# A change to a kernel

A Trainium2 kernel in raw Bass. Each change is traced through the code before it is run; then its result is given, and at the end why.

## The inputs

From the reference program:

~~~python
D_MODEL = 2048
BATCH = 1
SEQ = 256
DEPTH = 2
N_MIXERS = 2
N_A_LAYERS = (DEPTH + 1) // 2
N_B_LAYERS = DEPTH // 2
SWA_HEADS = 32
SWA_KV_HEADS = 4
SWA_HEAD_DIM = D_MODEL // SWA_HEADS
SWA_GROUP = SWA_HEADS // SWA_KV_HEADS
SWA_WINDOW = 128
SWA_BLOCK = SWA_WINDOW
SWA_QKV_COLS = (SWA_HEADS + 2 * SWA_KV_HEADS) * SWA_HEAD_DIM
DIFF_HEADS = 16
DIFF_HEAD_DIM = D_MODEL // (2 * DIFF_HEADS)
DIFF_V_DIM = 2 * DIFF_HEAD_DIM
Q_BLOCK = 128
MEM_LEN = 256
X_HEADS = 4
X_HEAD_DIM = 128
X_WIDTH = X_HEADS * X_HEAD_DIM
D_FF = 5632
CONV_WIDTH = 3
RMS_EPS = 1e-6
NEG_INF = -1e30
kernel_name = "hybrid_swa_sink_diffattn_memxattn_convffn"
_drawn_inputs = setup_inputs
def setup_inputs(seed: int = 0) -> dict:
    key = jax.random.key(seed)
    ks = iter(jax.random.split(key, 32))
    f32 = jnp.float32
    def normal(shape, scale):
        return jax.random.normal(next(ks), shape, f32) * scale
    def gain(shape):
        return 1.0 + normal(shape, 0.02)
    out_scale = (2.0 * DEPTH) ** -0.5
    return {
        "x": normal((BATCH, SEQ, D_MODEL), 1.0),
        "mem": normal((BATCH, MEM_LEN, D_MODEL), 1.0),
        "norm_mix": gain((DEPTH, D_MODEL)),
        "norm_cross": gain((DEPTH, D_MODEL)),
        "norm_mem": gain((DEPTH, D_MODEL)),
        "norm_ffn": gain((DEPTH, D_MODEL)),
        "norm_final": gain((D_MODEL,)),
        "swa_w_qkv": normal((N_A_LAYERS, D_MODEL, SWA_QKV_COLS), D_MODEL ** -0.5),
        "swa_w_o": normal((N_A_LAYERS, SWA_HEADS * SWA_HEAD_DIM, D_MODEL), (SWA_HEADS * SWA_HEAD_DIM) ** -0.5 * out_scale),
        "swa_sinks": normal((N_A_LAYERS, SWA_HEADS), 0.5),
        "diff_w_qkv": normal((N_B_LAYERS, D_MODEL, 3 * D_MODEL), D_MODEL ** -0.5),
        "diff_w_o": normal((N_B_LAYERS, DIFF_HEADS * DIFF_V_DIM, D_MODEL), (DIFF_HEADS * DIFF_V_DIM) ** -0.5 * out_scale),
        "diff_lambda_q1": normal((N_B_LAYERS, DIFF_HEAD_DIM), 0.1),
        "diff_lambda_k1": normal((N_B_LAYERS, DIFF_HEAD_DIM), 0.1),
        "diff_lambda_q2": normal((N_B_LAYERS, DIFF_HEAD_DIM), 0.1),
        "diff_lambda_k2": normal((N_B_LAYERS, DIFF_HEAD_DIM), 0.1),
        "diff_subln": gain((N_B_LAYERS, DIFF_V_DIM)),
        "x_w_q": normal((DEPTH, D_MODEL, X_WIDTH), D_MODEL ** -0.5),
        "x_w_kv": normal((DEPTH, D_MODEL, 2 * X_WIDTH), D_MODEL ** -0.5),
        "x_w_o": normal((DEPTH, X_WIDTH, D_MODEL), X_WIDTH ** -0.5 * out_scale),
        "ffn_w_up": normal((DEPTH, D_MODEL, 2 * D_FF), D_MODEL ** -0.5),
        "ffn_conv_w": normal((DEPTH, CONV_WIDTH, 2 * D_FF), CONV_WIDTH ** -0.5),
        "ffn_conv_b": normal((DEPTH, 2 * D_FF), 0.02),
        "ffn_w_down": normal((DEPTH, D_FF, D_MODEL), D_FF ** -0.5 * out_scale),
    }
def setup_inputs(seed=0):
    import zlib
    import numpy as np
    out = dict(_drawn_inputs(seed))
    spreads = {}
    factors = {'norm_mix': 4.917,
     'norm_cross': 8.0,
     'norm_mem': 8.0,
     'norm_ffn': 4.617,
     'norm_final': 2.787,
     'swa_sinks': 3.119,
     'diff_lambda_q2': 8.0,
     'diff_subln': 8.0,
     'ffn_conv_b': 4.715}
    for name, (base, spread) in spreads.items():
        noise = np.random.default_rng([zlib.crc32(name.encode()), seed]).standard_normal(out[name].shape)
        drawn = base * np.exp(spread * noise) if base else spread * noise
        out[name] = __import__('jax').numpy.asarray(drawn.astype(out[name].dtype))
    for name, factor in factors.items():
        out[name] = (out[name] * factor).astype(out[name].dtype)
    return out
~~~

## The kernel

This version passes the check below. Parts that the changes do not touch are left out, as marked.

~~~python
import math
from contextlib import ExitStack
import concourse.bass as bass
from concourse import mybir
F32 = mybir.dt.float32
F32R = mybir.dt.float32r
ALU = mybir.AluOpType
ACT = mybir.ActivationFunctionType
AX_X = mybir.AxisListType.X
P = 128
D_MODEL = 2048
SEQ = 256
MEM_LEN = 256
DEPTH = 2
CH = D_MODEL // P
KQ = CH // 4
TB = SEQ // P
# ... lines 18 to 24 left out
FF_CH = D_FF // P
FF_STEPS = FF_CH // 4
# ... lines 27 to 29 left out
SLOTS = 4
# ... lines 31 to 33 left out
B_X = [B_SWA + 5 + 4, None]
B_FF = [B_X[0] + 2, None]
B_DIFF = B_FF[0] + 3 * FF_STEPS
B_X[1] = B_DIFF + 12 + 4
B_FF[1] = B_X[1] + 2
UNITS = 4 * (B_FF[1] + 3 * FF_STEPS)
X_MEM = [0, 1]
X_MIX, X_CROSS, X_FFN = [2, 5], [3, 6], [4, 7]
R_MEM, R_MIX, R_CROSS, R_FFN, R_FINAL = 0, [1, 4], [2, 5], [3, 6], 7
G_MIX, G_CROSS, G_MEM, G_FFN = [0, 16], [32, 48], [64, 80], [96, 112]
G_FINAL = 128
def trunk(nc, x, mem, norm_mix, norm_cross, norm_mem, norm_ffn, norm_final,
# ... lines 46 to 49 left out
    with ExitStack() as ctx:
        def sb(name, shape, dt=F32):
            return ctx.enter_context(nc.sbuf_tensor(name, shape, dt))
        def sem(name):
            return ctx.enter_context(nc.semaphore(name))
        raw = sb("raw", [P, SLOTS, 4, 512])
        whi = sb("whi", [P, SLOTS, 4, 512], F32R)
        wlo = sb("wlo", [P, SLOTS, 4, 512], F32R)
        h = sb("h", [P, CH, SEQ])
# ... lines 59 to 66 stand in the diff
        rstd = sb("rstd", [P, 2, SEQ])
        rcol = sb("rcol", [P, 2, TB])
        ident = sb("ident", [P, P])
        ones = sb("ones", [P, P])
        dist_swa = sb("dist_swa", [P, 3 * P])
        dist_diff = sb("dist_diff", [P, 3 * P])
        gains = sb("gains", [P, 144])
        conv = sb("conv", [P, DEPTH, 4, 2 * FF_CH])
        cs = sb("cs", [P, 2, 4, 4])
        slopes = sb("slopes", [P, 12])
        sinks = sb("sinks", [P, SWA_HEADS])
        sinkg = sb("sinkg", [P, SWA_GROUP])
        subln = sb("subln", [P, 1])
        lamv = sb("lamv", [P, 4, DIFF_DIM])
        lams = sb("lams", [P, 4])
        warm = sb("warm", [P, R_FINAL + 1, 2])
        nlam = sb("nlam", [P, 1])
        stat = sb("stat", [P, 2, 5, 4])
# ... lines 85 to 91 left out
        last_ohi, last_olo = xhi[:, CH - 4:CH], xlo[:, CH - 4:CH]
# ... lines 93 to 100 left out
        pair = [ctx.enter_context(nc.psum_tensor(f"pair{i}", [P, 1024], F32)) for i in range(4)]
        PA, PB, PC, PD = pair
        GATE_BANKS = [p[:, 512 * i:512 * i + 512] for p in (PA, PB) for i in range(2)]
        UP_BANKS = [p[:, 512 * i:512 * i + 512] for p in (PC, PD) for i in range(2)]
        pt_ps, pv_ps = PD[:, 0:512], PD[:, 512:768]
        cross_s = [PC[:, 0:512], PC[:, 512:1024], PB[:, 0:512], PB[:, 512:1024]]
# ... lines 107 to 116 left out
        lo_ready = sem("lo_ready")
        units_used = sem("units_used")
# ... lines 119 to 140 left out
        stored = sem("stored")
        class Sems:
            def __init__(self, phase, names):
                self.of = {n: sem(f"{phase}_{n}") for n in names.split()}
            def __getitem__(self, name):
                return self.of[name]
        MIXER = ("q_evac k_evac group_ready h_added scores biased maxed negmax exped summed recips "
                 "p_ready pT pT_evac pv o_evac o_hi o_lo ")
        swa = Sems("swa", MIXER)
# ... lines 150 to 156 stand in the diff
        def hi_unit(act, b4, j):
            if isinstance(b4, int) and 4 * b4 + j >= UNITS:
                return
            s = j % SLOTS
            act.wait_ge(raw_landed[s], b4 * 16 + 16 * (j // 4 + 1))
            if not (isinstance(b4, int) and 4 * b4 + j < SLOTS):
                act.wait_ge(units_used, b4 * 4 + j - SLOTS + 1)
            act.activation(whi[:, s], raw[:, s], ACT.Copy).then_inc(hi_ready, 1)
        def lo_unit(dve, b4, j):
# ... lines 166 to 169 left out
            dve.tensor_tensor(wlo[:, s], raw[:, s], whi[:, s].bitcast(F32), ALU.subtract)\
               .then_inc(lo_ready, 1)
        def x_hi_quarter(act, src, col, cg):
            for c in range(4 * cg, 4 * cg + 4):
                ins = act.activation(xhi[:, c], src[:, c], ACT.Copy, scale=gain(col + c))
            ins.then_inc(x_hi, 1)
        def x_lo_quarter(dve, n, src, col, cg):
            dve.wait_ge(x_hi, 4 * n + cg + 1)
            for c in range(4 * cg, 4 * cg + 4):
                ins = dve.scalar_tensor_tensor(out=xlo[:, c], in0=src[:, c], scalar=gain(col + c),
                                               in1=xhi[:, c].bitcast(F32), op0=ALU.mult,
                                               op1=ALU.subtract)
            ins.then_inc(x_lo, 1)
        def squares(r, cg):
            own = [ckv[:, 0, i] for i in range(2)] if r == R_FINAL else \
                [work[:, i].rearrange("p c t -> p (c t)") for i in range(2)]
            return [ssum, sq, sq, sq][cg] if r < 2 else [ssum, sq, *own][cg]
        def square_quarter(act, r, src, cg):
            if cg >= 2 and r < 2:
                act.wait_ge(sq_added, 3 * r + cg - 1)
            part = src[:, 4 * cg:4 * cg + 4].rearrange("p c t -> p (c t)")
            act.activation(squares(r, cg), part, ACT.Square).then_inc(sq_ready, 1)
        def add_quarter(dve, r, cg):
# ... lines 193 to 195 left out
            dve.tensor_tensor(ssum, ssum, squares(r, cg), ALU.add).then_inc(sq_added, 1)
        def fold_sums(dve, r):
            dve.wait_ge(sq_added, 3 * r + 3)
            dve.tensor_tensor(ssum[:, 0:512], ssum[:, 0:512], ssum[:, 512:1024], ALU.add)\
               .then_inc(folded, 1)
            dve.wait_ge(folded, 2 * r + 1)
            dve.tensor_tensor(ssum[:, 0:256], ssum[:, 0:256], ssum[:, 256:512], ALU.add)\
# ... lines 203 to 207 left out
        def rstd_first(dve, r):
            dve.wait_ge(ssq_ready, r + 1)
            dve.tensor_scalar(ssum[:, 0:256], PC[:, 512:768], 1.0 / D_MODEL, EPS, ALU.mult, ALU.add)\
# ... lines 211 to 217 left out
        OUT_PAIR = [PA, PB, PD, PC]
        COLS = {R_MEM: 1, R_MIX[0]: 2, R_MIX[1]: 3}
# ... lines 220 to 229 left out
        def triple(pe, dst, ahi, alo, bhi, blo, start, stop):
            pe.matmul(dst, ahi, bhi, start=start, stop=False, skip_group_check=True)
            pe.matmul(dst, ahi, blo, start=False, stop=False, skip_group_check=True)
            return pe.matmul(dst, alo, bhi, start=False, stop=stop, skip_group_check=True)
        def proj_unit(pe, b4, j, dst, ahi, alo, kq, first, last, cols=4):
            s = j % SLOTS
            pe.wait_ge(lo_ready, b4 * 4 + j + 1)
            for m in range(cols):
                for k in range(4):
                    w = slice(m * P, (m + 1) * P)
                    ins = triple(pe, dst[:, m * SEQ:(m + 1) * SEQ], whi[:, s, k, w], wlo[:, s, k, w],
# ... lines 241 to 247 stand in the diff
                if m == 2 and added is not None:
# ... lines 249 to 258 stand in the diff
            pe.wait_ge(lo_ready, b4 * 4 + j + 1)
            for m in range(4):
                w = slice(m * P, (m + 1) * P)
                ins = triple(pe, dst[:, m * SEQ:(m + 1) * SEQ], whi[:, s, k, w], wlo[:, s, k, w],
                             ahi[:, k], alo[:, k], start=m % 2 == 0 and k == 0, stop=k == 3)
            return ins
        def token_unit(pe, b4, j, dst, kq, first, last, c0=0, n=512):
            s = j % SLOTS
            pe.wait_ge(lo_ready, b4 * 4 + j + 1)
            for b in range(TB):
                t = slice(b * P, (b + 1) * P)
                for k in range(4):
                    ins = triple(pe, dst[:, b * n:(b + 1) * n], xhi[:, 4 * kq + k, t],
                                 xlo[:, 4 * kq + k, t], whi[:, s, k, c0:c0 + n], wlo[:, s, k, c0:c0 + n],
                                 start=first and k == 0 and (b == 0 or n == 512), stop=last and k == 3)
            return ins
        def scaled_by_rstd(dve, dst, src, r, factor=1.0):
            n = src.shape[1] // SEQ
            v = src.rearrange("p (c t) -> p c t", c=n)
            return dve.scalar_tensor_tensor(
                out=dst, in0=v, scalar=factor,
                in1=rstd[:, r:r + 1].broadcast_to([P, n, SEQ]), op0=ALU.mult, op1=ALU.mult)
        def add_to_h(dve, src, nb):
            part = h[:, 4 * nb:4 * nb + 4].rearrange("p c t -> p (c t)")
            return dve.tensor_tensor(part, part, src, ALU.add)
# ... lines 284 to 294 left out
        def _(sp):
# ... lines 296 to 309 left out
            for l in range(DEPTH):
                w = by_rows(x_w_kv[l])
                for nb in range(2):
                    for kq in range(KQ):
                        load(B_MEM + 2 * l + nb, kq, w[:, 4 * kq:4 * kq + 4, 512 * nb:512 * nb + 512])
            def column_block(b4, w, nb, j0=0, step=1):
                for kq in range(KQ):
                    load(b4, j0 + step * kq, w[:, 4 * kq:4 * kq + 4, 512 * nb:512 * nb + 512])
# ... lines 318 to 334 left out
            def cross_and_ffn(l):
# ... lines 336 to 339 left out
                column_block(B_FF[l], wu, 0)
                column_block(B_FF[l] + 1, wu, FF_STEPS)
                with sp.Fori(1, FF_STEPS) as i:
# ... lines 343 to 345 left out
                    b4 = i * 3 + (B_FF[l] - 1)
                    for kq in range(KQ):
                        load(b4, kq, wu[:, 4 * kq:4 * kq + 4, bass.ds(gcol, 512)])
                    for kq in range(KQ):
# ... lines 350 to 352 left out
                for nb in range(4):
                    load(B_FF[l] + 3 * FF_STEPS - 1, nb, wd[:, FF_CH - 4:FF_CH, 512 * nb:512 * nb + 512])
# ... lines 355 to 359 left out
            with sp.Fori(1, 3) as g:
# ... lines 361 to 372 left out
                for i, col in enumerate((kcol, vcol)):
                    for kq in range(KQ):
# ... lines 375 to 407 left out
        def _(pe):
# ... lines 409 to 412 left out
            def turn_tokens(i, cg, dst):
# ... lines 414 to 416 left out
                for c in range(4):
                    for b in range(TB):
                        ins = pe.transpose(dst[:, c * SEQ + b * P:c * SEQ + (b + 1) * P],
                                           raw[:, 2 * i + b, cg, c * P:(c + 1) * P], ident[:])
                ins.then_inc(turned, 1)
            for cg in range(4):
                turn_tokens(0, cg, pair[cg])
            for cg in range(3):
                pe.wait_ge(mem_copied, cg + 2)
                turn_tokens(1, cg, pair[cg + 1])
            pe.wait_ge(x_copied, 1)
            turn_tokens(1, 3, PB)
# ... lines 429 to 441 left out
            for l in range(DEPTH):
                if l == 1:
                    pe.wait_ge(mem_kv, 1)
                for kq in range(KQ):
                    pe.wait_ge(x_lo, 4 * X_MEM[l] + kq + 1)
                    ins = proj_unit(pe, B_MEM + 2 * l, kq, PA, xhi, xlo, kq, kq == 0, kq == 3)
                    ins.then_inc(units_used, 1)
# ... lines 449 to 455 left out
                for kq in range(KQ):
                    ins = token_unit(pe, B_MEM + 2 * l + 1, kq, PB, kq, kq == 0, kq == 3)
                    ins.then_inc(units_used, 1)
# ... lines 459 to 461 left out
            for kq in range(KQ):
                pe.wait_ge(x_lo, 4 * X_MIX[0] + kq + 1)
# ... lines 464 to 466 left out
                token_unit(pe, B_SWA, kq, PD[:, 512:1024], kq, kq == 0, kq == 3, c0=256, n=256)\
                    .then_inc(units_used, 1)
            pe.wait_ge(rcol_ready, 1)
            ssq_matmul(pe, R_MIX[0])
            for kq in range(KQ):
                ins = proj_unit(pe, B_SWA + 1, kq, PA, xhi, xlo, kq, kq == 0, kq == 3)
                ins.then_inc(units_used, 1)
                if kq == 1:
                    turn_rstd(pe, R_MIX[0])
# ... lines 476 to 505 left out
            def o_unit(s, g, b4, j, nb, with_q):
                if nb == 0:
                    pe.wait_ge(s["o_lo"], g)
                    if s is swa:
# ... lines 510 to 512 left out
                elif with_q:
                    pe.wait_ge(s["h_added"], g * 4 - 4 + nb)
                elif nb >= 2:
                    pe.wait_ge(s["h_added"], g * 4 - 5 + nb)
                proj_unit(pe, b4, j, PB if with_q else pair[nb % 2], ohi, olo, 0, True, True)\
                    .then_inc(units_used, 1)
            def swa_group(g, with_q, with_o):
# ... lines 520 to 522 left out
                for j in range(8):
                    swa_scores(g, j)
                    if j % 2 == (0 if with_o else 1) and with_q:
                        if j < 2:
                            pe.wait_ge(swa["q_evac"], g * 2 + 2)
                        proj_unit(pe, b4, j if with_o else j // 2, PA, xhi, xlo, j // 2, j < 2, j >= 6)\
                            .then_inc(units_used, 1)
# ... lines 530 to 543 left out
            def last_part(s, b4, nb, k):
                pe.wait_ge(s["o_lo"], GROUPS + k // 2)
                if k == 0:
                    pe.wait_ge(s["h_added"], 11 + nb)
                ins = proj_part(pe, b4, nb, pair[nb], last_ohi, last_olo, k)
                if k == 3:
                    ins.then_inc(units_used, 1)
            def last_blocks(s, b4):
                for nb, k in ((0, 2), (1, 2), (0, 3), (1, 3)):
                    last_part(s, b4, nb, k)
                for nb in (2, 3):
                    proj_unit(pe, b4, nb, pair[nb], last_ohi, last_olo, 0, True, True)\
                        .then_inc(units_used, 1)
# ... lines 557 to 566 left out
            def cross(l):
                s = crs[l]
                prev = (swa, dif)[l]
                def cross_scores(j):
                    pe.wait_ge(s["q_evac"], j // 2 + 1)
                    if j == 0:
                        pe.wait_ge(prev["h_added"], 16)
# ... lines 574 to 590 left out
                def o_part(nb, k):
# ... lines 592 to 594 left out
                    ins = proj_part(pe, B_X[l] + 1, nb, pair[nb], ohi, olo, k)
                    if k == X_HEADS - 1:
                        ins.then_inc(units_used, 1)
                for kq in range(KQ - 1):
                    pe.wait_ge(x_lo, 4 * X_CROSS[l] + kq + 1)
                    if kq == 0:
                        pe.wait_ge(prev["h_added"], 13)
                    proj_unit(pe, B_X[l], kq, PA, xhi, xlo, kq, kq == 0, False)\
                        .then_inc(units_used, 1)
                pe.wait_ge(x_lo, 4 * X_CROSS[l] + KQ)
                ssq_matmul(pe, R_CROSS[l])
                pe.wait_ge(lo_ready, B_X[l] * 4 + KQ)
                for m in range(X_HEADS):
                    w = slice(m * P, (m + 1) * P)
                    for k in range(4):
                        ins = triple(pe, PA[:, m * SEQ:(m + 1) * SEQ], whi[:, KQ - 1, k, w],
                                     wlo[:, KQ - 1, k, w], xhi[:, 4 * KQ - 4 + k], xlo[:, 4 * KQ - 4 + k],
# ... lines 612 to 614 left out
                    if m == 3:
                        ins.then_inc(units_used, 1)
# ... lines 617 to 629 left out
                o_part(0, 1)
                o_part(1, 0)
                cross_pv(3)
                for nb, k in ((1, 1), (0, 2), (1, 2), (0, 3), (1, 3)):
                    o_part(nb, k)
                for nb in (2, 3):
                    proj_unit(pe, B_X[l] + 1, nb, pair[nb], ohi, olo, 0, True, True)\
                        .then_inc(units_used, 1)
            def mlp(l):
# ... lines 639 to 670 stand in the diff
                step(1, B_FF[l] + 2, False)
# ... lines 672 to 679 stand in the diff
                for kq in range(KQ):
                    if first_of_all:
                        pe.wait_ge(x_lo, 4 * X_MIX[1] + kq + 1)
                    if which == 2:
                        ins = token_unit(pe, b4, j0 + kq, PD, kq, kq == 0, kq == 3)
                    else:
                        ins = proj_unit(pe, b4, j0 + kq, pair[which], xhi, xlo, kq, kq == 0, kq == 3)
                    ins.then_inc(units_used, 1)
            diff_block(B_DIFF, 0, 0, True)
            pe.wait_ge(ffn[0]["h_added"], 4 * FF_STEPS)
            ssq_matmul(pe, R_MIX[1])
            diff_block(B_DIFF + 1, 0, 1)
            turn_rstd(pe, R_MIX[1])
            diff_block(B_DIFF + 2, 0, 2)
            def diff_scores(g, j):
                if j == 0:
                    pe.wait_ge(dif["q_evac"], g + 1)
                    pe.wait_ge(dif["k_evac"], g + 1)
                    if not isinstance(g, int) or g >= 1:
# ... lines 699 to 727 left out
            def key_value_blocks(g, b4, j0, behind):
                for kq in range(KQ):
                    proj_unit(pe, b4, j0 + kq, PB, xhi, xlo, kq, kq == 0, kq == 3)\
                        .then_inc(units_used, 1)
# ... lines 732 to 742 left out
                for kq in range(KQ):
                    token_unit(pe, b4, j0 + 4 + kq, PD, kq, kq == 0, kq == 3).then_inc(units_used, 1)
            for j in range(DIFF_GROUP):
                diff_scores(0, j)
                proj_unit(pe, B_DIFF + 3, j, PA, xhi, xlo, j, j == 0, j == 3).then_inc(units_used, 1)
# ... lines 748 to 752 left out
            with pe.Fori(1, 3) as g:
                b4 = g * 4 + (B_DIFF + 2)
                for j in range(DIFF_GROUP):
# ... lines 756 to 758 left out
                    proj_unit(pe, b4, 2 * j, PA, xhi, xlo, j, j == 0, j == 3).then_inc(units_used, 1)
# ... lines 760 to 764 left out
                pe.wait_ge(dif["h_added"], g * 4)
# ... lines 766 to 783 left out
            half_norm_sums(0)
            o_unit(dif, 3, b4, 3, 3, False)
            diff_turn(3, 3)
            diff_pv(3, 3)
            half_norm_sums(1)
            last_part(dif, B_DIFF + 15, 0, 0)
            last_part(dif, B_DIFF + 15, 1, 0)
            last_part(dif, B_DIFF + 15, 0, 1)
            last_part(dif, B_DIFF + 15, 1, 1)
            last_blocks(dif, B_DIFF + 15)
            cross(1)
            mlp(1)
            for cg in range(4):
                if cg == 2:
                    pe.wait_ge(ffn[1]["h_added"], 4 * FF_STEPS)
                if cg == 3:
                    pe.wait_ge(sq_added, 3 * R_FINAL + 2)
                    pe.wait_ge(sq_ready, 4 * R_FINAL + 4)
                    for b in range(TB):
                        for i, part in enumerate((ssum, squares(R_FINAL, 3))):
                            for c in range(4):
                                t = c * SEQ + b * P
                                ins = pe.matmul(PC[:, b:b + 1], part[:, t:t + P], ones[:, 0:1],
                                                start=i == 0 and c == 0, stop=i == 1 and c == 3)
                    ins.then_inc(ssq_ready, 1)
                    pe.wait_ge(var_ready, R_FINAL + 1)
# ... lines 810 to 816 left out
        def _(act):
# ... lines 818 to 820 left out
            for cg in range(4):
# ... lines 822 to 824 left out
                act.activation(h[:, 4 * cg:4 * cg + 4].rearrange("p c t -> p (c t)"),
                               pair[(1, 2, 3, 1)[cg]][:], ACT.Copy).then_inc(x_copied, 1)
# ... lines 827 to 833 left out
            for t in range(16):
# ... lines 835 to 838 left out
                if 5 <= t < 9:
                    act.wait_ge(units_used, t)
# ... lines 841 to 843 left out
                if 9 <= t < 13:
# ... lines 845 to 847 left out
                    square_quarter(act, R_MIX[0], h, t - 9)
                if t >= 13:
                    act.wait_ge(units_used, t)
                    x_hi_quarter(act, h, G_MIX[0], t - 13)
            act.wait_ge(units_used, 16)
            x_hi_quarter(act, h, G_MIX[0], 3)
            for t in range(8):
                hi_unit(act, B_SWA, t + AHEAD)
                if t == 4:
                    root(act, R_MIX[0])
# ... lines 858 to 876 left out
            def o_hi_all(s, g, src_ready):
                act.wait_ge(s[src_ready], g * 4 + 4 if src_ready == "o_evac" else g + 1)
                if not isinstance(g, int) or g >= 1:
                    act.wait_ge(s["h_added"], g * 4)
                act.activation(ohi[:], o_sb, ACT.Copy).then_inc(s["o_hi"], 1)
            def o_hi_half(s, i):
                if s is swa:
# ... lines 884 to 888 left out
            def swa_group(g, with_q, with_o):
# ... lines 890 to 892 left out
                for j in range(8):
                    if with_q and with_o:
                        hi_unit(act, b4, j + AHEAD)
                    elif j % 2 == (0 if with_q else 1):
# ... lines 897 to 915 left out
            def final_blocks(s, b4, n, r, col, added):
                for nb in range(4):
                    hi_unit(act, b4, nb + AHEAD)
                    act.wait_ge(s["h_added"], added + nb + 1)
                    if n is None:
                        square_quarter(act, r, h, nb)
                        for c in range(4 * nb, 4 * nb + 4):
                            ins = act.activation(memT[:, c], h[:, c], ACT.Copy, scale=gain(col + c))
                        ins.then_inc(y_ready, 1)
                    else:
                        x_hi_quarter(act, h, col, nb)
                        square_quarter(act, r, h, nb)
                act.activation(warm[:, r, 0:1], ones[:, 0:1], ACT.Sqrt)
            final_blocks(swa, B_SWA + 8, X_CROSS[0], R_CROSS[0], G_CROSS[0], 12)
            def cross(l):
# ... lines 931 to 939 left out
                def o_hi(j):
                    act.wait_ge(s["pv"], j + 1)
                    act.activation(ohi[:, j], cross_o[j % 2], ACT.Copy).then_inc(s["o_hi"], 1)
                for t in range(KQ - 1):
# ... lines 944 to 957 left out
                hi_unit(act, B_X[l], KQ - 1 + AHEAD)
                o_hi(3)
                final_blocks(s, B_X[l] + 1, X_FFN[l], R_FFN[l], G_FFN[l], 0)
            def mlp(l):
                s = ffn[l]
                def low_part(n, done, p):
                    if not isinstance(n, int) or n > 0:
                        act.wait_ge(s["third_tap"], n)
                    act.wait_ge(units_used, done)
# ... lines 967 to 969 left out
                    ins.then_inc(s["low_part"], 1)
                def first_tap(n, side, y):
                    act.wait_ge(s["taps"], n + 1)
                    act.wait_ge(s["u_ready"], n + 1)
# ... lines 974 to 976 left out
                    ins.then_inc(s["first_tap"], 1)
                def silu(i):
                    act.wait_ge(s["third_tap"], i * 2 + 1)
# ... lines 980 to 1091 left out
            def half_root(i):
                act.wait_ge(dif["o_var"], GROUPS + i)
                part = q_flat[:, 512 * i:512 * i + 512]
                act.activation(part, part, ACT.Sqrt).then_inc(dif["o_root"], 1)
# ... lines 1096 to 1113 left out
            act.wait_ge(var_ready, R_FINAL + 1)
# ... lines 1115 to 1118 left out
        def _(dve):
# ... lines 1120 to 1122 left out
            for cg in range(4):
                dve.wait_ge(turned, cg + 1)
                dve.tensor_copy(memT[:, 4 * cg:4 * cg + 4].rearrange("p c t -> p (c t)"), pair[cg][:])\
# ... lines 1126 to 1136 left out
            dve.tensor_reduce(lams[:, 0:2], pairs[:, :, 0], AX_X, ALU.add).then_inc(lam_step, 1)
# ... lines 1138 to 1148 left out
            dve.tensor_scalar(nlam[:], nlam[:], -LAMBDA_INIT, None, ALU.add).then_inc(lam_step, 1)
            def evac_mem_k(l):
                dve.wait_ge(units_used, 8 * l + 4)
                scaled_by_rstd(dve, ck[l], PA[:], 0).then_inc(mem_kv, 1)
            def evac_mem_v(l):
                dve.wait_ge(units_used, 8 * l + 8)
                dve.wait_ge(rcol_ready, 1)
                dve.tensor_scalar(cv[l][:, 0], PB[:, 0:512], rcol[:, 0, 0:1], None, ALU.mult)
                dve.tensor_scalar(cv[l][:, 1], PB[:, 512:1024], rcol[:, 0, 1:2], None, ALU.mult)\
                   .then_inc(mem_kv, 1)
            for t in range(16):
# ... lines 1160 to 1172 left out
                if 10 <= t < 13:
                    add_quarter(dve, R_MIX[0], t - 9)
                if t == 12:
                    evac_mem_k(1)
                    fold_sums(dve, R_MIX[0])
                if t >= 13:
                    x_lo_quarter(dve, X_MIX[0], h, G_MIX[0], t - 13)
            evac_mem_v(1)
            x_lo_quarter(dve, X_MIX[0], h, G_MIX[0], 3)
            for t in range(8):
                lo_unit(dve, B_SWA, t + AHEAD)
                if t == 4:
                    rstd_first(dve, R_MIX[0])
                    rstd_last(dve, R_MIX[0])
                    dve.wait_ge(rstd_ready, 2)
                    for kv in range(SWA_KV):
                        src = slice(64 * (kv % 2), 64 * (kv % 2) + 64)
                        for half in (slice(0, 64), slice(64, P)):
                            dve.tensor_tensor(k_sb[half, kv], PD[src, (kv // 2) * SEQ:(kv // 2 + 1) * SEQ],
                                              rstd[src, 1], ALU.mult)
                if t == 7:
                    copy_rcol(dve, R_MIX[0])
# ... lines 1195 to 1199 left out
            def evac_q(s, g, done, factor):
                dve.wait_ge(units_used, done)
                scaled_by_rstd(dve, q_sb, PA[:], 1, factor).then_inc(s["q_evac"], 1)
            def swa_queries(i, done):
                dve.wait_ge(units_used, done)
# ... lines 1205 to 1212 left out
            def swa_bias_max(g, j):
# ... lines 1214 to 1218 left out
                dve.scalar_tensor_tensor(out=pbuf[:, a, 0:384], in0=dist_swa[:], scalar=slopes[:, j:j + 1],
                                         in1=PC[:, 512 * a:512 * a + 384], op0=ALU.mult, op1=ALU.add)\
# ... lines 1221 to 1228 left out
            def swa_normalize(g, j):
# ... lines 1230 to 1232 left out
                dve.tensor_tensor(stat[:, a, 2, 0:2], stat[:, a, 2, 0:2], stat[:, a, 3, 0:2], ALU.add)\
                   .then_inc(swa["summed"], 1)
                dve.wait_ge(swa["summed"], n + 1)
# ... lines 1236 to 1240 left out
            def o_lo_all(s, g):
                dve.wait_ge(s["o_hi"], g + 1)
                dve.tensor_tensor(olo[:], o_sb, ohi[:].bitcast(F32), ALU.subtract).then_inc(s["o_lo"], 1)
            def o_lo_half(s, i):
                part = slice(2 * i, 2 * i + 2)
                dve.wait_ge(s["o_hi"], GROUPS + i)
                dve.tensor_tensor(last_olo[:, part], o_sb[:, part], last_ohi[:, part].bitcast(F32),
                                  ALU.subtract).then_inc(s["o_lo"], 1)
            def add_block(s, b4, j, src, nb):
                dve.wait_ge(units_used, b4 * 4 + j + 1)
                add_to_h(dve, src, nb).then_inc(s["h_added"], 1)
            def swa_group(g, with_q, with_o):
# ... lines 1253 to 1255 left out
                src = [PB, PB, PB, PB] if with_q else [PA, PB, PA, PB]
                for j in range(8):
# ... lines 1258 to 1260 left out
                    if with_o and j >= 2 and j % 2 == 0:
                        add_block(swa, b4, j - 1 if with_q else j // 2 - 1, src[j // 2 - 1][:], j // 2 - 1)
                    if with_q and with_o:
                        lo_unit(dve, b4, j + AHEAD)
                    elif j % 2 == (0 if with_q else 1):
# ... lines 1266 to 1273 left out
                if with_o:
                    add_block(swa, b4, 7 if with_q else 3, src[3][:], 3)
# ... lines 1276 to 1282 left out
                    o_lo_all(swa, g)
                else:
                    o_lo_half(swa, 1)
            dve.wait_ge(consts_landed, 16 * 11)
            dve.wait_ge(swa["k_evac"], 1)
            swa_prepare(0)
            for i in range(2):
                swa_queries(i, 4 * B_SWA + 8)
            swa_group(0, True, False)
# ... lines 1292 to 1303 stand in the diff
                    if nb < 4:
                        lo_unit(dve, b4, nb + AHEAD)
                    if nb == 3 and n is not None:
                        add_quarter(dve, r, 1)
                if n is None:
                    return
                for cg in (2, 3):
                    add_quarter(dve, r, cg)
                fold_sums(dve, r)
            final_blocks(swa, B_SWA + 8, X_CROSS[0], R_CROSS[0], G_CROSS[0], 12, (0, 1, 2, 3))
            def cross(l):
                s = crs[l]
                def queries(i):
                    if i == 0:
                        dve.wait_ge(s["q_proj"], 1)
                    else:
                        dve.wait_ge(units_used, 4 * B_X[l] + 4)
# ... lines 1321 to 1331 left out
                def normalize(j):
# ... lines 1333 to 1337 left out
                    for b in range(TB):
                        part = cross_p[:, j, b * 256:(b + 1) * 256]
                        ins = dve.tensor_scalar(part, part, stat[:, j % 2, 4, c0 + b:c0 + b + 1], None, ALU.mult)
                    ins.then_inc(s["p_ready"], 1)
                def o_lo(j):
                    dve.wait_ge(s["o_hi"], j + 1)
                    dve.tensor_tensor(olo[:, j], cross_o[j % 2], ohi[:, j].bitcast(F32), ALU.subtract)\
# ... lines 1345 to 1364 left out
                lo_unit(dve, B_X[l], KQ - 1 + AHEAD)
                o_lo(3)
                final_blocks(s, B_X[l] + 1, X_FFN[l], R_FFN[l], G_FFN[l], 0, (0, 1, 2, 3))
            def mlp(l):
                s = ffn[l]
                def evac_u(n, side, chunk, p):
                    if not isinstance(n, int) or n > 0:
                        dve.wait_ge(s["third_tap"], n)
                    dve.tensor_copy(cs[:, side], conv[:, l, :, bass.ds(chunk, 4)]).then_inc(s["taps"], 1)
                    dve.wait_ge(s["low_part"], n + 1)
                    for i in range(2):
                        high = p[i][:].rearrange("p (m a t) -> p m a t", m=2, a=2)[:, :, 0]
                        part = u_sb[:, 2 * i:2 * i + 2]
                        ins = dve.tensor_tensor(part, high, part, ALU.add)
                    ins.then_inc(s["summed"], 1)
                    dve.wait_ge(s["summed"], n + 1)
                    dve.tensor_tensor(u_sb, u_sb, rstd[:, 1:2].broadcast_to([P, 4, SEQ]), ALU.mult)\
                       .then_inc(s["u_ready"], 1)
                def taps(n, side, y):
                    dve.wait_ge(s["first_tap"], n + 1)
                    for m in range(4):
                        ins = dve.scalar_tensor_tensor(out=y[:, m, 1:], in0=u_sb[:, m, :-1],
                                                       scalar=cs[:, side, 1, m:m + 1], in1=y[:, m, 1:],
                                                       op0=ALU.mult, op1=ALU.add)
                    ins.then_inc(s["second_tap"], 1)
                    dve.wait_ge(s["second_tap"], n + 1)
                    for m in range(4):
                        ins = dve.scalar_tensor_tensor(out=y[:, m, 2:], in0=u_sb[:, m, :-2],
                                                       scalar=cs[:, side, 0, m:m + 1], in1=y[:, m, 2:],
                                                       op0=ALU.mult, op1=ALU.add)
                    ins.then_inc(s["third_tap"], 1)
                def gate_times_up(i):
                    dve.wait_ge(s["silu"], i + 1)
                    dve.wait_ge(s["third_tap"], i * 2 + 2)
                    dve.tensor_tensor(yu_sb, yu_sb, yg_sb, ALU.mult).then_inc(s["gated"], 1)
                def g_lo(i, lo, hi):
                    dve.wait_ge(s["g_hi"], i + 1)
                    dve.tensor_tensor(lo, yu_sb, hi.bitcast(F32), ALU.subtract).then_inc(s["g_lo"], 1)
                def step(i, b4, after_down, last=False):
# ... lines 1404 to 1410 stand in the diff
                            taps(i * 2 - 1, 1, yu_sb)
                            gate_times_up(i - 1)
                        if t == 2:
                            g_lo(i - 1, olo[:], ohi[:])
                        if t == 4:
                            evac_u(i * 2, 0, i * 4, pair[0:2])
                        if t == 7:
                            taps(i * 2, 0, yg_sb)
# ... lines 1419 to 1425 stand in the diff
                        if t == 10 and last:
                            g_lo(i, xlo[:, CH - 4:CH], xhi[:, CH - 4:CH])
                        lo_unit(dve, b4, t + AHEAD)
                for t in range(3):
                    lo_unit(dve, B_FF[l], t + AHEAD)
                rstd_first(dve, R_FFN[l])
                rstd_last(dve, R_FFN[l])
                lo_unit(dve, B_FF[l], 3 + AHEAD)
                dve.wait_ge(rstd_ready, R_FFN[l] + 1)
                evac_u(0, 0, 0, pair[0:2])
                for t in range(4, 8):
                    if t == 6:
                        taps(0, 0, yg_sb)
                    lo_unit(dve, B_FF[l], t + AHEAD)
                step(1, B_FF[l] + 2, False)
# ... lines 1441 to 1451 stand in the diff
                dve.wait_ge(units_used, done)
                scaled_by_rstd(dve, k_sb, PB[:], 1).then_inc(dif["k_evac"], 1)
            def evac_v(g, done):
                dve.wait_ge(units_used, done)
                dve.tensor_scalar(diff_v[:, 0], PD[:, 0:512], rcol[:, 1, 0:1], None, ALU.mult)
                dve.tensor_scalar(diff_v[:, 1], PD[:, 512:1024], rcol[:, 1, 1:2], None, ALU.mult)\
                   .then_inc(dif["v_evac"], 1)
            for t in range(12):
                lo_unit(dve, B_DIFF, t + AHEAD)
                if t == 4:
                    rstd_first(dve, R_MIX[1])
                    rstd_last(dve, R_MIX[1])
                    dve.wait_ge(rstd_ready, R_MIX[1] + 1)
                    evac_q(dif, 0, 4 * B_DIFF + 4, DIFF_DIM ** -0.5)
                if t == 8:
                    copy_rcol(dve, R_MIX[1])
# ... lines 1468 to 1470 left out
            def diff_bias_max(g, j):
# ... lines 1472 to 1478 left out
                for m in range(2):
                    ins = dve.scalar_tensor_tensor(out=pbuf[:, a, 384 * m:384 * m + 384], in0=dist_diff[:],
                                                   scalar=slopes[:, 8 + j:9 + j],
                                                   in1=PC[:, 512 * m:512 * m + 384], op0=ALU.mult, op1=ALU.add)
# ... lines 1483 to 1492 left out
            def diff_combine(g, j):
# ... lines 1494 to 1498 left out
                dve.tensor_scalar(stat[:, a, 3, 0:2], stat[:, a, 4, 2:4], nlam[:], None, ALU.mult)\
                   .then_inc(dif["summed"], 1)
                dve.wait_ge(dif["summed"], n + 1)
# ... lines 1502 to 1506 left out
                for b, c in enumerate((slice(0, P), slice(P, 3 * P))):
                    c1 = slice(c.start + 384, c.stop + 384)
                    ins = dve.scalar_tensor_tensor(out=pbuf[:, a, c], in0=pbuf[:, a, c],
                                                   scalar=stat[:, a, 4, b:b + 1], in1=pbuf[:, a, c1],
                                                   op0=ALU.mult, op1=ALU.add)
                ins.then_inc(dif["p_ready"], 1)
            def diff_norm_first(g):
                dve.wait_ge(dif["o_ssq"], g + 1)
                dve.wait_ge(dif["pv"], g * 4 + 4)
                dve.tensor_scalar(ssum, PC[:], 1.0 / P, EPS, ALU.mult, ALU.add).then_inc(dif["o_var"], 1)
# ... lines 1517 to 1523 left out
            def beside_key_value_blocks(g, b4, j0, q_done, behind):
# ... lines 1525 to 1529 left out
                for t in range(8):
                    lo_unit(dve, b4, j0 + t + AHEAD)
# ... lines 1532 to 1534 left out
                    if t == 4:
                        evac_k(g + 1, b4 * 4 + j0 + 4)
                    if t == 5:
                        o_lo_all(dif, g)
                evac_v(g + 1, b4 * 4 + j0 + 8)
# ... lines 1540 to 1544 left out
            with dve.Fori(1, 3) as g:
                b4 = g * 4 + (B_DIFF + 2)
                for j in range(4):
                    diff_bias_max(g, j)
                    if j >= 1:
                        add_block(dif, b4, 2 * j - 1, PB[:], j - 1)
# ... lines 1551 to 1553 left out
                add_block(dif, b4, 7, PB[:], 3)
                beside_key_value_blocks(g, b4, 8, b4 * 4 + 7, False)
            def half_norm_first(i):
                dve.wait_ge(dif["o_ssq"], GROUPS + i)
                dve.tensor_scalar(q_flat[:, 512 * i:512 * i + 512], PC[:, 512 * i:512 * i + 512],
                                  1.0 / P, EPS, ALU.mult, ALU.add).then_inc(dif["o_var"], 1)
            def half_norm_last(i):
                part = q_flat[:, 512 * i:512 * i + 512]
                dve.wait_ge(dif["o_root"], GROUPS + i)
                dve.reciprocal(part, part).then_inc(dif["o_rstd"], 1)
                dve.wait_ge(dif["o_rstd"], GROUPS + i)
                out = o_sb[:, 2 * i:2 * i + 2].rearrange("p c t -> p (c t)")
                dve.scalar_tensor_tensor(out=out, in0=out, scalar=subln[:], in1=part, op0=ALU.mult,
                                         op1=ALU.mult).then_inc(dif["o_normed"], 1)
            b4 = B_DIFF + 14
            for j in range(4):
                diff_bias_max(3, j)
                if j >= 1:
                    add_block(dif, b4, j - 1, pair[(j - 1) % 2][:], j - 1)
# ... lines 1573 to 1580 left out
            add_block(dif, b4, 3, PB[:], 3)
# ... lines 1582 to 1584 left out
            final_blocks(dif, B_DIFF + 15, X_CROSS[1], R_CROSS[1], G_CROSS[1], 12, (0, 1, 2, 3))
            cross(1)
            mlp(1)
            dve.wait_ge(ssq_ready, R_FINAL + 1)
            dve.tensor_scalar(lams[:, 0:2], PC[:, 0:TB], 1.0 / D_MODEL, EPS, ALU.mult, ALU.add)\
               .then_inc(var_ready, 1)
            dve.wait_ge(root_ready, R_FINAL + 1)
# ... lines 1592 to 1627 left out
~~~

## The check

Each version is built for the chip and then run in the instruction-level simulator with its race detector on. The run must end, and the outputs must be finite and agree with the reference within bounds. A version can fail by a data race, a semaphore race, a deadlock, NaN or inf, wrong values, a read of memory that it has not written, or a refusal by the build. The simulator fills memory that was never written with NaN and refuses most reads of bytes that still belong to an earlier tile.

## Change 1, to the kernel above

~~~diff
--- before.py
+++ after.py
@@ -59,8 +59,8 @@
         xx = sb("xx", [P, CH, 2, SEQ], F32R)
         xhi, xlo = xx[:, :, 0], xx[:, :, 1]
         work = sb("work", [P, 4, 4, SEQ])
-        ohi = sb("ohi", [P, 4, SEQ], F32R)
-        olo = sb("olo", [P, 4, SEQ], F32R)
+        oo = sb("oo", [P, 4, 2, SEQ], F32R)
+        ohi, olo = oo[:, :, 0], oo[:, :, 1]
         ckv = sb("ckv", [P, DEPTH, 2, 4 * SEQ])
         pbuf = sb("pbuf", [P, 2, 768])
         ptbuf = sb("ptbuf", [P, 2, 512])
@@ -150,7 +150,7 @@
         dif = Sems("diff", MIXER + "v_evac scaled o_sq o_ssq o_var o_root o_rstd o_normed")
         crs = [Sems(f"cross{l}", "q_proj q_evac scores maxed negmax exped recips p_ready pT "
                                  "pT_evac pv o_hi o_lo h_added") for l in range(DEPTH)]
-        ffn = [Sems(f"ffn{l}", "low_part summed u_ready taps first_tap second_tap third_tap "
+        ffn = [Sems(f"ffn{l}", "low_part summed h_half u_ready taps first_tap second_tap third_tap "
                                "silu gated g_hi g_lo h_added") for l in range(DEPTH)]
         def gain(col):
             return gains[:, col:col + 1]
@@ -241,7 +241,7 @@
                                  ahi[:, 4 * kq + k], alo[:, 4 * kq + k],
                                  start=first and m % 2 == 0 and k == 0, stop=last and k == 3)
             return ins
-        def wide_unit(pe, b4, j, banks, kq, added=None, count=None):
+        def wide_unit(pe, b4, j, banks, act2, kq, last, added=None, count=None):
             s = j % SLOTS
             pe.wait_ge(lo_ready, b4 * 4 + j + 1)
             for m in range(4):
@@ -249,10 +249,10 @@
                     pe.wait_ge(added, count)
                 for k in range(4):
                     w, c = slice(m * P, (m + 1) * P), 4 * kq + k
-                    pe.matmul(banks[m], whi[:, s, k, w], xx[:, c].rearrange("p a t -> p (a t)"),
+                    pe.matmul(banks[m], whi[:, s, k, w], act2[:, c].rearrange("p a t -> p (a t)"),
                               start=c == 0, stop=False, skip_group_check=True)
-                    ins = pe.matmul(banks[m][:, 0:SEQ], wlo[:, s, k, w], xhi[:, c], start=False,
-                                    stop=c == CH - 1, skip_group_check=True)
+                    ins = pe.matmul(banks[m][:, 0:SEQ], wlo[:, s, k, w], act2[:, c, 0], start=False,
+                                    stop=last and k == 3, skip_group_check=True)
             return ins
         def proj_part(pe, b4, j, dst, ahi, alo, k):
             s = j % SLOTS
@@ -639,32 +639,36 @@
                 s = ffn[l]
                 def in_block(b4, j0, banks, kq0=0):
                     for kq in range(kq0, KQ):
-                        wide_unit(pe, b4, j0 + kq, banks, kq).then_inc(units_used, 1)
-                def down(i, b4, j0, ghi, glo, banks):
+                        wide_unit(pe, b4, j0 + kq, banks, xx, kq, kq == KQ - 1).then_inc(units_used, 1)
+                def down(i, b4, j0, g2, last=False):
                     pe.wait_ge(s["g_lo"], i + 1)
                     for nb in range(4):
-                        if nb >= 2:
+                        if nb == 1:
+                            pe.wait_ge(s["summed"], i * 2 + (2 if last else 4))
+                        if nb >= 2 or last:
                             pe.wait_ge(s["h_added"], i * 4 + nb - 1)
-                        proj_unit(pe, b4, j0 + nb, banks[nb % 2], ghi, glo, 0, True, True)\
+                        wide_unit(pe, b4, j0 + nb, (GATE_BANKS, UP_BANKS)[nb % 2], g2, 0, True)\
                             .then_inc(units_used, 1)
                 def step(i, b4, after_down):
                     if after_down:
                         pe.wait_ge(s["h_added"], i * 4 - 5)
-                        wide_unit(pe, b4, 0, GATE_BANKS, 0, s["h_added"], i * 4 - 4).then_inc(units_used, 1)
+                        wide_unit(pe, b4, 0, GATE_BANKS, xx, 0, False).then_inc(units_used, 1)
                     else:
                         pe.wait_ge(s["summed"], 1)
-                        wide_unit(pe, b4, 0, GATE_BANKS, 0).then_inc(units_used, 1)
+                        wide_unit(pe, b4, 0, GATE_BANKS, xx, 0, False).then_inc(units_used, 1)
                     in_block(b4, 0, GATE_BANKS, 1)
                     pe.wait_ge(s["summed"], i * 2)
+                    if after_down:
+                        pe.wait_ge(s["h_added"], i * 4 - 4)
                     in_block(b4, 4, UP_BANKS)
                     pe.wait_ge(s["summed"], i * 2 + 1)
-                    down(i - 1, b4, 8, ohi, olo, pair[0:2])
+                    down(i - 1, b4, 8, oo)
                 pe.wait_ge(crs[l]["h_added"], 2)
                 for kq in range(KQ):
                     pe.wait_ge(x_lo, 4 * X_FFN[l] + kq + 1)
                     if kq == KQ - 1:
                         ssq_matmul(pe, R_FFN[l])
-                    wide_unit(pe, B_FF[l], kq, GATE_BANKS, kq).then_inc(units_used, 1)
+                    wide_unit(pe, B_FF[l], kq, GATE_BANKS, xx, kq, kq == KQ - 1).then_inc(units_used, 1)
                 pe.wait_ge(crs[l]["h_added"], 4)
                 pe.wait_ge(var_ready, R_FFN[l] + 1)
                 in_block(B_FF[l] + 1, 0, UP_BANKS)
@@ -672,8 +676,7 @@
                 with pe.Fori(2, FF_STEPS - 1) as i:
                     step(i, i * 3 + (B_FF[l] - 1), True)
                 step(FF_STEPS - 1, B_FF[l] + 3 * FF_STEPS - 4, True)
-                pe.wait_ge(s["summed"], 2 * FF_STEPS)
-                down(FF_STEPS - 1, B_FF[l] + 3 * FF_STEPS - 1, 0, xhi[:, CH - 4:CH], xlo[:, CH - 4:CH], pair[2:4])
+                down(FF_STEPS - 1, B_FF[l] + 3 * FF_STEPS - 1, 0, xx[:, CH - 4:CH], True)
             cross(0)
             mlp(0)
             def diff_block(b4, j0, which, first_of_all=False):
@@ -1292,12 +1295,27 @@
             with dve.Fori(1, 3) as g:
                 swa_group(g, True, True)
             swa_group(3, False, True)
+            def add_wide(s, b4, j, p, nb, count):
+                dve.wait_ge(units_used, b4 * 4 + j + 1)
+                for i in range(2):
+                    part = h[:, 4 * nb + 2 * i:4 * nb + 2 * i + 2]
+                    ins = dve.tensor_tensor(part, part, p[i][:].rearrange("p (m a t) -> p m a t", m=2, a=2)[:, :, 0],
+                                            ALU.add)
+                ins.then_inc(s["h_half"], 1)
+                dve.wait_ge(s["h_half"], count)
+                for i in range(2):
+                    part = h[:, 4 * nb + 2 * i:4 * nb + 2 * i + 2]
+                    ins = dve.tensor_tensor(part, part, p[i][:].rearrange("p (m a t) -> p m a t", m=2, a=2)[:, :, 1],
+                                            ALU.add)
+                ins.then_inc(s["h_added"], 1)
             def final_blocks(s, b4, n, r, col, added, banks):
                 for nb in range(5):
                     if n is None and nb == 3:
                         add_quarter(dve, r, 1)
                         add_quarter(dve, r, 2)
-                    if nb < 4:
+                    if nb < 4 and banks is None:
+                        add_wide(s, b4, nb, pair[2 * (nb % 2):2 * (nb % 2) + 2], nb, 4 * FF_STEPS - 3 + nb)
+                    elif nb < 4:
                         add_block(s, b4, nb, pair[banks[nb % len(banks)]][:], nb)
                     if nb >= 1 and n is not None:
                         x_lo_quarter(dve, n, h, col, nb - 1)
@@ -1404,7 +1422,7 @@
                     for t in range(12):
                         if t == 0:
                             if after_down:
-                                add_block(s, b4, -1, PB[:], 3)
+                                add_wide(s, b4, -1, pair[2:4], 3, i * 4 - 4)
                             else:
                                 evac_u(1, 1, FF_CH, pair[2:4])
                         if t == 1:
@@ -1419,7 +1437,8 @@
                         if t == 8:
                             evac_u(i * 2 + 1, 1, i * 4 + FF_CH, pair[2:4])
                         if t >= 9:
-                            add_block(s, b4, t - 1, pair[(t - 9) % 2][:], t - 9)
+                            add_wide(s, b4, t - 1, pair[2 * ((t - 9) % 2):2 * ((t - 9) % 2) + 2], t - 9,
+                                     i * 4 + (t - 12))
                         if t == 9 and last:
                             taps(i * 2 + 1, 1, yu_sb)
                             gate_times_up(i)
@@ -1441,11 +1460,11 @@
                 with dve.Fori(2, FF_STEPS - 1) as i:
                     step(i, i * 3 + (B_FF[l] - 1), True)
                 step(FF_STEPS - 1, B_FF[l] + 3 * FF_STEPS - 4, True, True)
-                add_block(s, B_FF[l] + 3 * FF_STEPS - 1, -1, PB[:], 3)
+                add_wide(s, B_FF[l] + 3 * FF_STEPS - 1, -1, pair[2:4], 3, 4 * FF_STEPS - 4)
                 if l == 0:
-                    final_blocks(s, B_FF[l] + 3 * FF_STEPS - 1, X_MIX[1], R_MIX[1], G_MIX[1], 0, (2, 3))
+                    final_blocks(s, B_FF[l] + 3 * FF_STEPS - 1, X_MIX[1], R_MIX[1], G_MIX[1], 0, None)
                 else:
-                    final_blocks(s, B_FF[l] + 3 * FF_STEPS - 1, None, R_FINAL, G_FINAL, 0, (2, 3))
+                    final_blocks(s, B_FF[l] + 3 * FF_STEPS - 1, None, R_FINAL, G_FINAL, 0, None)
             cross(0)
             mlp(0)
             def evac_k(g, done):
~~~

### Trace

1. Hunks in order.
 - `oo` [P,4,2,SEQ] replaces `ohi` and `olo`, which become views of the same total bytes.
 - Semaphore `h_half` is added per layer.
 - `wide_unit` takes `act2` and `last`; its moving operand is `act2[:, c]` (512 columns) into one bank per `m`.
 - `down` now uses `wide_unit`: even `nb` writes GATE_BANKS (PA, PB), odd `nb` writes UP_BANKS (PC, PD). Its waits on `summed` and `h_added` change.
 - `step` waits for `h_added` before the gate block and again before the up block.
 - The last `down` reads `xx[:, CH-4:CH]` and no longer uses only `pair[2:4]`.
 - DVE gains `add_wide`, and `final_blocks` with `banks is None` uses it.
 - The steps and both final calls are switched to `add_wide`.

2. Are the operands legal and the sums complete? `oo[:, c]` flattens to 512 contiguous elements, one bank of output. The hi×hi product lands in columns 0:256, hi×lo in 256:512, and `wlo` times `act2[:, c, 0]` adds to 0:256. `start=c == 0` clears the whole bank once, before every other write to it. With kq=0, c runs 0..3 and stop falls at k=3. `add_wide` views each 1024-column pair as m=2, a=2, t=256 and adds a=0, then a=1, to two chunks of `h`. That makes [P,2,256] on every operand, with one PSUM input per instruction. The values are complete.

3. Is the same-engine reread of `h` guarded? The Trainium skill's VectorE page warns that DRAIN does not protect a read-after-write. `dve.wait_ge(s["h_half"], count)` stands between the two phases. Write n for the down group. The count needed is 4n+nb+1. In `step(i)`, n=i-1, so t=9 needs 4i-3, and `i * 4 + (t - 12)` gives 4i-3; t=11 gives 4i-1. The carried nb=3 in the following step i' uses 4i'-4 = 4(n+1). For i=1 the counts are 1, 2, 3, and step 2 gives 4. The final carried one is 4F-4 with F = FF_STEPS = 11, so 40; the final blocks give 41 to 44. All agree. Only DVE increments it.

4. Steady-state banks, middle trip i=5, n=4. Gate values are released by `summed` 2i+1 = 11, waited before `down`. `nb == 1` waits `summed` 2n+4 = 12, which is evac_u(11) on UP_BANKS. nb=2 waits `h_added` 17 (nb=0 added), and nb=3 waits 18 (nb=1 added). Next trip, i=6: the gate block waits 6·4-5 = 19, so nb=2 has left PA/PB. The up block waits 20, so nb=3 has left PC/PD. Every reuse is closed inside the loop.

5. Can the new `summed` wait hang? DVE does `evac_u(i*2+1)` at t=8, before waiting for unit 8 at t=9. That evacuation needs the up block and ACT's low part. ACT's step body is left out, but DVE already required the same low part before its first down add. The printed lines show no new cycle.

6. Last down, n=10. nb=0 waits `h_added` 39, which is the previous nb=2, out of PA/PB. nb=1 waits `summed` 22 and `h_added` 40, out of PC/PD. nb=2 writes PA/PB again after 41, and nb=3 writes PC/PD after 42. So PA and PB hold nb=2's result until `h_added` reaches 43. In the old code the last downs stayed in `pair[2:4]`, leaving PA and PB free at this point.

7. Who writes PA next in layer 0? `diff_block(B_DIFF, 0, 0, True)` writes `pair[0]` = PA. Its kq=0 waits `x_lo` quarter 0 and `lo_ready` for the first B_DIFF unit. DVE's `final_blocks` does add 0; then add 1 and `x_lo_quarter` 0; then add 2. So `x_lo` can pass before add 2 reads PA. `lo_ready` for that unit is index 4 = nb+AHEAD. With AHEAD=3 it is produced at nb=1, before add 2; with AHEAD=2 it comes after add 2. AHEAD is in left-out lines, so this site stays conditional. The wait `ffn[0]["h_added"], 4 * FF_STEPS` comes only after the block. PE's own last wait is 42, which covers only add 1.

8. Who writes PA and PB after `mlp(1)`? The output loop uses `OUT_PAIR = [PA, PB, PD, PC]`. The printed waits are `if cg == 2: pe.wait_ge(ffn[1]["h_added"], 4 * FF_STEPS)` and those of cg=3. For cg=0 and cg=1 no `h_added` wait is printed, and the transpose lines are left out. ACT's `y_ready` is incremented once per nb, after that nb's `h_added` alone. If the hidden transpose waits for its own quarter, cg=0 may write PA once `y_ready` is 1, meaning nb=0 was added.

9. Does anything else order those writes after add 2? PE program order gives only nb=3's wait on `h_added` 42, meaning add 1 is finished. DVE's add 2 waits only for unit nb=2 to complete, then reads PA and PB four times. No further weight unit exists after the last block, so `lo_ready` gives no edge. PE finishes nb=3 and may start transposing into PA while add 2 is still unordered with it. cg=1 into PB stands the same way, since `y_ready` 2 implies only add 1. The h_added wait at cg=2 fits the old layout, where only PC and PD were pending.

10. Would the pair be a hazard rather than a delay? The PSUM page of the Trainium skill says TensorE writing and VectorE reading one bank × quadrant together raises a collision, and software must guard by bank. All 128 partitions are involved. PE's likely slower nb=3 unit may let add 2 finish first in time, but that is duration, not an edge.

11. Remaining places. `ssq_matmul(pe, R_MIX[1])` into PC and the PB and PD diff blocks follow `h_added` 44, so they are ordered. The views `ohi[:]` and `olo[:]` are three-dimensional in the printed uses, as the strided `last_ohi` already was. Total space is unchanged.

12. Weighing: arithmetic, counts and the loop's banks hold. The moved last down puts nb=2 into PA/PB, while the following PA/PB writers keep waits made for PC/PD. The final transposes are the stronger site, and the layer-0 diff block is met earlier if AHEAD is 3. The forecast is an unordered PE write against DVE's add read in PSUM, a data race.

Verdict before the run: it fails with a data race (chance of passing: 10 in 100).

### Result

The version failed with a data race.

~~~text
PsumBankConflict: PSUM bank conflict (core 0): PE WRITE(pair0) and the earlier DVE READ(pair0) both use PSUM bank 0, partitions 0-31, and nothing orders them: the earlier instruction is DVE instruction #1121 and engine PE is only synchronized with DVE instructions through #1120.
Prior Instruction I-12951 : DVE TensorTensor wait:S[units_used]>=191 out=[dt.float32@h_set+2048:[[4096, 128], [1, 512]]] in=[dt.float32@h_set+2048:[[4096, 128], [1, 512]], dt.float32@pair0_set:[[1024, 128], [512, 2], [1, 256]]] op=AluOpType.add 
Current Instruction I-5398 :  PE Matmult wait:S[lo_ready]>=193 out=[dt.float32@pair0_set:[[1024, 128], [1, 256]]] in=[dt.float32r@xx_set:[[8192, 128], [1, 256]], dt.float32r@whi_set:[[8192, 128], [1, 128]]] start_tensor_calc=True stop_tensor_calc=False tile_size=(128, 128) tile_position=(0, 0) 
~~~

## Trying a fix

Step 7 found it: PE I-5398, `lo_ready` 193, is the first B_DIFF unit into `pair0`; DVE I-12951, `units_used` 191, is the nb=2 add into `h`. PE must wait for `h_added` 43 when leaving `mlp`, which also mends the transposes of steps 8 and 9.

~~~diff
--- before.py
+++ after.py
@@ -678,4 +678,5 @@
                 step(FF_STEPS - 1, B_FF[l] + 3 * FF_STEPS - 4, True)
                 down(FF_STEPS - 1, B_FF[l] + 3 * FF_STEPS - 1, 0, xx[:, CH - 4:CH], True)
+                pe.wait_ge(s["h_added"], 4 * FF_STEPS - 1)
             cross(0)
             mlp(0)
~~~

The final adds raise `h_added` to 41 through 44, so 43 means that nb=2 has left PA and PB; the existing waits for 44 still guard PC and PD. The nb=2 add needs only units already issued and earlier DVE and ACT work, so no cycle appears. The extra wait counts increments of one engine in order. The main risk is a second fault in layer 1 or the output, hidden by left-out lines. Chance of passing: 88 in 100.

The patched version passed the check.

The run confirms that no unordered pair is left in the simulator; the patched version was not run on a chip. The patch cures the fault and keeps the wide `down`. It gives up starting the first `diff_block` unit before the nb=2 add, an overlap that PA cannot allow. The one line serves both layers. No run tested the layer 1 wait alone, so the need for it there is not proven. Separate waits before `diff_block` and before the `cg` loop would also do.

## Why change 1 failed

The rule is in the message ("nothing orders them") and in the PSUM page of the Trainium skill: TensorE and VectorE at one bank and quadrant together collide. Before the change the last `down` stayed in `pair[2:4]`, and its own waits, up to `h_added` 42, covered the last reads of PA and PB. A chip would be harmed whenever the two accesses overlap; that overlap is not run.

The trace in hindsight. The forecast was right. Steps 6 and 7 decided it: nb=2 in PA and PB until `h_added` reaches 43, PE's last wait at 42, and `diff_block` entering on `x_lo` and `lo_ready` alone. Step 7 left its site open on the unprinted AHEAD; the reported pair settles that the race exists there and fits AHEAD 3. Steps 8 and 9 rested on left-out transpose lines, and step 12 ranked them as "the stronger site"; the run stopped earlier, so that second race remains not run. The patched version guards both sites with the wait for 43 at the end of `mlp`.

To carry over. When a change moves the last results of a phase to other PSUM banks, find the next writer of each bank in the code after that phase and check that its waits cover the last read of that bank, since waits placed for the old banks may come too late.
